# A change to a kernel

A Trainium2 kernel in raw Bass. Each change is traced through the code before it is run; then its result is given, and at the end why.

## The inputs

From the reference program:

~~~python
D_MODEL = 1024
BATCH = 1
SEQ = 256
DEPTH = 2
CHUNK = 64
N_META = 16
N_PAD = CHUNK - N_META
N_MIXERS = 2
RMS_EPS = 1e-6
L2_EPS = 1e-6
GDN_QK_HEADS = 8
GDN_V_HEADS = 16
GDN_HEAD_DIM = 128
GDN_CONV = 4
GDN_KEY_DIM = GDN_QK_HEADS * GDN_HEAD_DIM
GDN_VAL_DIM = GDN_V_HEADS * GDN_HEAD_DIM
GDN_QKV_DIM = 2 * GDN_KEY_DIM + GDN_VAL_DIM
GDN_IN = GDN_QKV_DIM + GDN_VAL_DIM + 2 * GDN_V_HEADS
ML_HEADS = 4
ML_QK_DIM = 128
ML_V_DIM = 256
ML_GATE_CAP = 15.0
ML_QK_TOT = ML_HEADS * ML_QK_DIM
ML_V_TOT = ML_HEADS * ML_V_DIM
ML_IN = 2 * ML_QK_TOT + 2 * ML_V_TOT + 2 * ML_HEADS
FFN_DIM = 2816
FFN_CONV = 3
N_GDN_LAYERS = (DEPTH + 1) // 2
N_ML_LAYERS = DEPTH // 2
DEPTH_2 = 1
MEM_LEN = 256
CHUNK_2 = 128
SG_GROUPS = 8
SG_GROUP_DIM = 64
SG_WIDTH = SG_GROUPS * SG_GROUP_DIM
MLA_HEADS = 8
MLA_NOPE = 64
MLA_ROPE = 32
MLA_V = 64
MLA_QK = MLA_NOPE + MLA_ROPE
MLA_Q_RANK = 384
MLA_KV_RANK = 256
MLA_WIDTH = MLA_HEADS * MLA_V
MEM_HEADS = 4
MEM_HEAD_DIM = 128
N_BRANCH = 3
def setup_inputs(seed=0):
    out = dict(first_inputs(seed))
    for name, value in second_inputs(seed + 1).items():
        if name != "x":
            out[name + "_2"] = value
    return out
def setup_inputs(seed=0):
    import zlib
    import numpy as np
    out = dict(_drawn_inputs(seed))
    spreads = {}
    factors = {'ffn_conv_b': 4.093,
     'ffn1_norm_2': 5.904,
     'mix_norm_2': 5.487,
     'b_gate_2': 8.0,
     'sg_ln_g_2': 22.352,
     'sg_ln_b_2': 47.763,
     'sg_b_2': 3.609,
     'mla_cq_norm_2': 8.0,
     'mla_ckv_norm_2': 8.0,
     'mla_q_norm_2': 8.0,
     'mla_k_norm_2': 8.0,
     'mem_norm_2': 8.0,
     'mem_q_norm_2': 8.0,
     'mem_k_norm_2': 8.0,
     'ffn2_norm_2': 6.057}
    for name, (base, spread) in spreads.items():
        noise = np.random.default_rng([zlib.crc32(name.encode()), seed]).standard_normal(out[name].shape)
        drawn = base * np.exp(spread * noise) if base else spread * noise
        out[name] = __import__('jax').numpy.asarray(drawn.astype(out[name].dtype))
    for name, factor in factors.items():
        out[name] = (out[name] * factor).astype(out[name].dtype)
    return out
~~~

## The kernel

This version passes the check below. Parts that the changes do not touch are left out, as marked.

~~~python
from contextlib import ExitStack
import numpy as np
import concourse.bass as bass
from concourse import mybir
F32 = mybir.dt.float32
F32R = mybir.dt.float32r
I32 = mybir.dt.int32
ALU = mybir.AluOpType
ACT = mybir.ActivationFunctionType
AX_X = mybir.AxisListType.X
P = 128
D = 1024
# ... lines 13 to 16 left out
TILES = [(0, META), (META, P), (META + P, P)]
# ... lines 18 to 21 left out
MLA_H, NOPE, ROPE, QK = 8, 64, 32, 96
# ... lines 23 to 64 left out
def plan():
    out, slab, product, part = {}, 0, 0, 0
# ... lines 67 to 89 left out
    at = 0
# ... lines 91 to 104 left out
class Steps:
# ... lines 106 to 114 left out
    def inc(self, ins, name, step=None):
        self.pos[name] = self.pos.get(name, 0) + 1
        if step is not None:
            key = (name, step)
            assert self.seen.get(key, self.pos[name]) == self.pos[name], key
            self.seen[key] = self.pos[name]
        self.seen[name] = max(self.seen.get(name, 0), self.pos[name])
        return ins.then_inc(self.sem(name), 1)
    def value(self, name, step, turn=0):
        per = self.counts.get(name, 1)
        at = per if step == "last" else self.counts.get((name, step), 1)
# ... lines 126 to 128 left out
    def at(self, name, step="last", turn=0):
        return self.sem(name), self.value(name, step, turn)
# ... lines 131 to 134 left out
def program(nc, x_t, meta_t, mem_t, positions, stream, consts, params, sg_w_t, sg_bias, out_t, counts):
    with ExitStack() as ctx:
# ... lines 137 to 141 left out
        S = Steps(make_sem, counts)
# ... lines 143 to 145 left out
        with nc.sbuf_tensor("w_spare", [P, 2 * SPLIT_SLOTS * SLOT], F32) as t:
            spare = t
# ... lines 148 to 158 left out
        work = sb("work", [P, WORK])
        ps = [ctx.enter_context(nc.psum_tensor(f"bank{i}", [P, 512], F32))[:, :] for i in range(8)]
# ... lines 161 to 163 left out
        def pm(name, col=0):
            at, _ = PARAM_COLS[name]
            return Pm[:, at + col:at + col + 1]
        def area(at, *shape, of=None):
            n = int(np.prod(shape))
            v = (work if of is None else of)[:, at:at + n]
            if len(shape) == 2:
                v = v.rearrange("p (a b) -> p a b", b=shape[1])
            if len(shape) == 3:
                v = v.rearrange("p (a b c) -> p a b c", b=shape[1], c=shape[2])
            return v
        ident, ones = cn("ident"), cn("ones")
# ... lines 176 to 179 left out
        x_in = [S.sem(f"x_in{half}") for half in range(2)]
        class Unit:
# ... lines 182 to 190 left out
            def bank(self, m=0):
                return ps[(self.ph.product0 + self.at + m) % BANKS]
            def free(self, ins, m=0):
                return ins.then_inc(bank_free[(self.ph.product0 + self.at + m) % BANKS], 1)
# ... lines 195 to 199 left out
        def split_slab(eng, which, s, ph=None, i=None):
# ... lines 201 to 204 left out
            if which == "hi":
# ... lines 206 to 208 left out
                eng.activation(w_hi[:, slot, 0:size], raw_w, ACT.Copy).then_inc(hi_done, 1)
            else:
                eng.wait_ge(hi_done, at(SLOTS, s + 1))
                eng.tensor_tensor(w_lo[:, slot, 0:size], raw_w, w_hi[:, slot, 0:size].bitcast(F32), ALU.subtract).then_inc(lo_done, 1)
# ... lines 213 to 289 left out
        def stream_pe(pe, name, x, n, between=None, lead=0, after_block=None, after_lead=None):
            ph = PLAN[name]
            kb = ph.blocks // ph.parts
            def slab(j, i, looped):
# ... lines 294 to 301 left out
                for m in range(ph.parts):
# ... lines 303 to 309 left out
                    for k in range(kb):
                        at = (m * kb + k) * P
                        first, last = begins and k == 0, ends and k == kb - 1
# ... lines 313 to 351 left out
        A_HI, A_LO = (area(A_AT + i * DB * A_STEP, DB, A_STEP, of=work_r) for i in range(2))
        A2_HI, A2_LO = (area(A2_AT + i * DB * SEQ, DB, SEQ, of=work_r) for i in range(2))
        STEPS = 8
        def split_act(act, use, src, hi, blocks, n, ready=None):
            S.begin("x_hi")
            per = blocks // STEPS
            for i in range(STEPS):
                if ready is not None:
                    ready(per * i + per - 1)
                k = slice(per * i, per * i + per)
                S.inc(act.activation(hi[:, k, 0:n], src[:, k, 0:n], ACT.Copy), "x_hi", i)
        def split_dve(dve, use, src, hi, lo, blocks, n):
            S.begin("x_lo")
            per = blocks // STEPS
            for i in range(STEPS):
                k = slice(per * i, per * i + per)
                dve.wait_ge(*S.at("x_hi", i, use))
                S.inc(dve.tensor_tensor(lo[:, k, 0:n], src[:, k, 0:n], hi[:, k, 0:n].bitcast(F32), ALU.subtract), "x_lo", i)
# ... lines 370 to 389 left out
        def norm_act(act, use, src, blocks, n, width, ready=None, kind="norm", table=True):
# ... lines 391 to 399 left out
            S.inc(act.activation(rms_of[kind][:, 1, 0:n], stat[kind][:, 0:n], ACT.Sqrt, bias=bias, scale=1.0 / width), f"{kind}_act", "rms")
# ... lines 401 to 458 left out
        def rown_act(act, use, squares, n, rows, scale, eps, table=True):
# ... lines 460 to 466 left out
            S.inc(act.activation(rrow[0:rows, 1, 0:n], ps[5 if use == 3 else 4][0:rows, 0:n], ACT.Sqrt, bias=eps[0:rows, :], scale=scale), "rown_act", "root")
# ... lines 468 to 490 left out
        colv = sb("colv", [P, 3, 3, HV])
        colb = sb("colb", [P, 3, HV])
        bc = area(8704, 16, T)
        qn = area(8704 + 4352, 2, T)
        kn = area(8704 + 4896, 2, T)
        qd = area(8704 + 5440, 4, T)
        vs = area(8704 + 6528, 4, T)
        St = area(8704 + 7616, 4, P)
        St2 = area(8704 + 8128, 4, P)
# ... lines 500 to 516 stand in the diff
        kn0, qn0 = (sqw[:, 1024 + 128 * i:1024 + 128 * (i + 1)].rearrange("p (a b) -> p a b", b=META) for i in range(2))
        obc = area(8704, HV, T)
        osq = area(8704 + 16 * T, HV, T)
        zs = sqw[:, 0:4 * T].rearrange("p (a b) -> p a b", b=T)
        hid_hi, hid_lo = (area(i * FB * T, FB, T, of=work_r) for i in range(2))
        hid1_hi, hid1_lo = (area(i * FB * SEQ, FB, SEQ, of=work_r) for i in range(2))
        f_at = 2 * FB * T
        raw = [area(f_at + i * 2 * (T + 2), 2, T + 2) for i in range(2)]
        y_gu = [area(f_at + 4 * (T + 2) + i * 2 * T, 2, T) for i in range(2)]
# ... lines 526 to 533 left out
        Wt = [[area(14300 + 656 * h + at, T - t0) for t0, at in ((0, 0), (META, T), (META + P, T + 2 * P))] for h in range(ML_H)]
# ... lines 535 to 548 left out
        O_HI, O_LO = area(0, HV, T, of=work_r), area(8704 + 16 * T, HV, T, of=work_r)
        ML_HI, ML_LO = area(DB * T, DB, T, of=work_r), area(18108 + DB * T, DB, T, of=work_r)
# ... lines 551 to 560 left out
        def rows_log_act(act):
# ... lines 562 to 564 left out
            S.inc(act.activation(row[R_Y], row[R_Y], ACT.Exp, scale=-1.0), "rows_act")
# ... lines 566 to 568 left out
        def rows_sum_dve(dve):
# ... lines 570 to 575 left out
            for t0, c in TILES:
                S.inc(dve.tensor_tensor_scan(row[R_G][:, t0:t0 + c], row[R_Y][:, t0:t0 + c], row[R_X][:, t0:t0 + c], 0.0,
                                             ALU.mult, ALU.add), "rows_dve")
            S.own(dve, "rows_dve")
            for t0, c in TILES:
                S.inc(dve.tensor_scalar(row[R_EGL][:, t0:t0 + c], row[R_G][:, t0:t0 + c], row[R_G][:, t0 + c - 1:t0 + c], -1.0,
                                        ALU.subtract, ALU.mult), "rows_dve", "diff" if t0 == TILES[-1][0] else None)
# ... lines 583 to 590 left out
        def rows_pe(pe):
            pe.wait_ge(*S.at("rows_dve", "rows"))
            for c, (t0, n) in enumerate(TILES):
                for q, r in enumerate((R_BETA, R_G, R_EGL, R_NBEG)):
                    mm = pe.transpose(PSB[0:n, (c * 4 + q) * HV:(c * 4 + q + 1) * HV], row[r][:, t0:t0 + n], ident[0:HV, 0:HV])
            S.inc(mm, "rows_pe")
        def cols_dve(dve):
            dve.wait_ge(*S.at("rows_pe"))
            for c, (t0, n) in enumerate(TILES):
# ... lines 600 to 603 left out
        at, n = PARAM_COLS["gdn_conv"]
        gdn_taps = Pm[:, at:at + n].rearrange("p (b t) -> p b t", t=4)
        def qkv_act(act):
            def project(un):
# ... lines 608 to 610 left out
                act.activation(raw_c[:, un.j % 4, 3:T + 3], un.bank()[:, 0:T], ACT.Copy)
                un.free(act.activation(conv_y[:, un.j % 4, :], un.bank()[:, 0:T], ACT.Copy, scale=gdn_taps[:, un.u, 3:4]))
# ... lines 613 to 619 left out
            def beside(slab):
                if slab == 1:
                    rows_beta_act(act)
                elif slab == 2:
                    rows_log_act(act)
                elif slab == 5:
                    rows_exp_act(act)
                elif slab == 10:
                    first_decay_act(act)
                elif slab == 12:
                    rown_act(act, 0, [], T, 16, cn("l2_scale")[0:16, :], cn("l2_eps"), table=False)
            each_product(act, "gdn_qkv", 1, project, split="hi", late=silu, lag=2, between=beside)
        def qkv_dve(dve):
# ... lines 633 to 640 left out
            def beside(slab):
                if slab == 3:
                    rows_sum_dve(dve)
                elif slab == 6:
                    rows_last_dve(dve)
                elif slab == 8:
                    cols_dve(dve)
                elif slab == 9:
                    S.own(dve, "cols_dve")
                    first_diff_dve(dve)
                elif slab == 11:
                    first_decay_dve(dve)
                elif slab == 13:
                    rown_dve(dve, 0, T, 16)
                elif slab == 15:
                    first_keys_dve(dve)
            each_product(dve, "gdn_qkv", 1, body, split="lo", between=beside)
        def qkv_pe(pe, slab):
            if slab == 7:
                rows_pe(pe)
            if slab == 4:
                pe.wait_ge(consts_in, 16)
            for k in (2 * slab - 8, 2 * slab - 7) if 4 <= slab < 12 else ():
                pe.wait_ge(S.sem("rown_squares"), k + 1)
                mm = pe.matmul(ps[4][0:16, 0:T], cn("row_of", 15 - k, 16), sqh[:, k, :], start=(k == 0), stop=(k == 15))
                if k == 15:
# ... lines 667 to 672 stand in the diff
        def two(v):
            return v.unsqueeze(2).broadcast_to([v.shape[0], v.shape[1], 2, v.shape[-1]])
        def by2(v):
            return v.rearrange("p (a b) n -> p a b n", b=2)
        def over(v, n):
            return v.unsqueeze(1).broadcast_to([v.shape[0], n, v.shape[-1]])
        def down(v, n):
            return v.unsqueeze(2).broadcast_to([v.shape[0], v.shape[1], n])
        def first_pool(pool):
            inc = lambda ins, step=None: S.inc(ins, "first_pool", step)
# ... lines 683 to 693 left out
            fetch_gate_rows(pool, 0)
            fetch_norm_rows(pool, 0)
            for l in range(1, L0):
                if l == 1:
                    pool.wait_ge(*S.at("first_dve", "XT0"))
                else:
                    pool.wait_ge(*S.at("first_pe", f"Y{l - 1}"))
                inc(pool.tensor_tensor(c0["Am"], c0["A0T"], over(lvl[0:META, l, 0:META], HV), ALU.mult), f"Am{l}")
        def first_diff_dve(dve):
            dve.wait_ge(S.sem("first_rows_in"), 16)
            S.inc(dve.tensor_tensor(c0["dec"], bc0[0:META, 32:48, :], over(cn("causal")[0:META, 0:META], HV), ALU.add), "first_dve")
            S.own(dve, "first_dve")
            S.inc(dve.tensor_tensor(c0["dec"], c0["dec"], down(colv[0:META, 0, 1, :], META), ALU.subtract), "first_dve", "diff")
        def first_decay_dve(dve):
            dve.wait_ge(*S.at("first_act", "dec"))
# ... lines 709 to 715 left out
        def first_dve(dve):
            inc = lambda ins, step=None: S.inc(ins, "first_dve", step)
            own = lambda: S.own(dve, "first_dve")
            own()
            dve.wait_ge(*S.at("first_pe", "kq"))
            kk, kq = (ps[6][0:META, 128 * i:128 * (i + 1)].rearrange("p (a b) -> p a b", b=META) for i in range(2))
            inc(dve.tensor_tensor(by2(c0["A0T"]), two(kk), by2(c0["decb"]), ALU.mult))
            own()
            inc(dve.tensor_tensor(c0["Y"], c0["A0T"], over(lvl[0:META, 0, 0:META], HV), ALU.mult))
            own()
            inc(dve.tensor_tensor(c0["XT"], over(ident[0:META, 0:META], HV), c0["Y"], ALU.subtract), "XT0")
            inc(dve.tensor_tensor(by2(c0["attn"]), two(kq), by2(c0["dec"]), ALU.mult), "attn")
            def values(half):
                dve.wait_ge(*S.at("first_pe", f"vtok{half}"))
                for b in (2 * half, 2 * half + 1):
                    inc(dve.tensor_tensor(vb0[0:META, 4 * b:4 * b + 4, :], tile4(ps[2 + b][0:META, :]),
                                          down(colv[0:META, 0, 0, 4 * b:4 * b + 4], P), ALU.mult), "vb" if b == 3 else None)
            for l in range(1, L0):
                if l < L0 - 1:
                    dve.wait_ge(*S.at("first_pe", f"XX{l}"))
                    inc(dve.tensor_tensor(c0["X"], c0["X"], ps[7][0:META, 256:512].rearrange("p (a b) -> p a b", b=META), ALU.subtract))
                dve.wait_ge(*S.at("first_pe", f"XXT{l}"))
                inc(dve.tensor_tensor(c0["XT"], c0["XT"], ps[6][0:META, 256:512].rearrange("p (a b) -> p a b", b=META), ALU.subtract), f"XT{l}")
                if l == 1:
                    for b in range(2):
                        kt = two(tile4(ps[b][0:META, :]))
                        inc(dve.tensor_tensor(by2(ktl0[0:META, 8 * b:8 * b + 8, :]), kt, by2(down(colv[0:META, 0, 2, 8 * b:8 * b + 8], P)), ALU.mult),
                            "ktl" if b else None)
                    values(0)
                elif l == 2:
                    values(1)
            ahead_kn(dve, 0)
            ahead_diff(dve, 0)
            dve.wait_ge(*S.at("first_pe", "S"))
            for b in range(2):
                inc(dve.tensor_copy(St0[:, 4 * b:4 * b + 4, :], tile4(ps[b])), "S" if b else None)
        def first_decay_act(act):
            act.wait_ge(*S.at("first_dve", "diff"))
# ... lines 754 to 759 stand in the diff
                act.wait_ge(*S.at("first_pe", f"Y{l}"))
                inc(act.activation(c0["Y"], ps[7][0:META, 0:256].rearrange("p (a b) -> p a b", b=META), ACT.Copy), f"Y{l}")
            act.wait_ge(*S.at("first_pe", "vn"))
            for b in range(4):
                inc(act.activation(vb0[0:META, 4 * b:4 * b + 4, :], tile4(ps[2 + b][0:META, :]), ACT.Copy), "vn" if b == 3 else None)
            ahead_exp(act, 0)
            act.wait_ge(*S.at("first_pe", "S"))
            for b in (2, 3):
                inc(act.activation(St0[:, 4 * b:4 * b + 4, :], tile4(ps[b]), ACT.Copy), "S" if b == 3 else None)
            act.wait_ge(*S.at("first_pe", "o"))
            inc(act.activation(qkv[:, 16:32, 0:META], ps[6][:, 0:256].rearrange("p (a b) -> p a b", b=META), ACT.Copy), "o")
# ... lines 771 to 776 stand in the diff
                mm = pe.matmul(small(6, 0, 8 + h), kn0[:, h, :], qn0[:, h, :], start=True, stop=True)
            inc(mm, "kq")
            def keys():
                pe.wait_ge(*S.at("qkv_act", turn=31 + CONV_AHEAD))
                for h in range(HQ):
                    mm = pe.transpose(ps[h // 4][0:META, h % 4 * P:(h % 4 + 1) * P], kn0[:, h, :], ident)
                inc(mm, "ktok")
            def values(half):
                for h in range(8 * half, 8 * half + 8):
                    mm = pe.transpose(ps[2 + h // 4][0:META, h % 4 * P:(h % 4 + 1) * P], qkv[:, 16 + h, 0:META], ident)
                inc(mm, f"vtok{half}")
            pe.wait_ge(*S.at("first_dve", "XT0"))
            for h in range(HV):
                mm = pe.transpose(small(7, 1, h), c0["XT"][:, h, :], ident[0:META, 0:META])
            inc(mm, "X")
            for l in range(1, L0):
                pe.wait_ge(*S.at("first_pool", f"Am{l}"))
                if l == 1:
                    pe.wait_ge(*S.at("first_act", "X"))
                pe.wait_ge(*S.at("first_dve", f"XT{l - 1}"))
                for h in range(HV):
                    mm = pe.matmul(small(7, 0, h), c0["Am"][:, h, :], c0["X"][:, h, :], start=True, stop=True)
                inc(mm, f"Y{l}")
# ... lines 800 to 805 stand in the diff
                    for h in range(HV):
                        mm = pe.matmul(small(7, 1, h), c0["XT"][:, h, :], c0["Y"][:, h, :], start=True, stop=True)
                    inc(mm, f"XX{l}")
                if l == 1:
                    pe.wait_ge(*S.at("first_dve", "attn"))
                for h in range(HV):
                    mm = pe.matmul(small(6, 1, h), c0["Y"][:, h, :], c0["XT"][:, h, :], start=True, stop=True)
                inc(mm, f"XXT{l}")
                if l == 1:
                    values(0)
            pe.wait_ge(*S.at("first_dve", f"XT{L0 - 1}"))
            for h in range(HV):
                mm = pe.matmul(ps[2 + h // 4][0:META, h % 4 * P:(h % 4 + 1) * P], c0["XT"][:, h, :], vb0[0:META, h, :], start=True, stop=True)
            inc(mm, "vn")
            pe.wait_ge(*S.at("first_act", "vn"))
# ... lines 821 to 823 left out
            for h in range(HV):
                mm = pe.matmul(ps[6][:, h * META:(h + 1) * META], vb0[0:META, h, :], c0["attn"][:, h, :], start=True, stop=True)
            inc(mm, "o")
        def fetch_gate_rows(pool, t):
            pool.dma_start(bc[:, 4:16, :].rearrange("p (a b) t -> p a b t", b=4),
                           on_all(scratch, t * (4 * T) + 16 * T, (16 * T, 3), (T, 4), (1, T))).then_inc(S.sem("bc_in"), 16)
        def fetch_norm_rows(pool, t):
            pool.dma_start(bc[:, 0:4, :].rearrange("p (a b) t -> p a b t", b=2),
                           on_all(scratch, t * (2 * T), (8 * T, 2), (T, 2), (1, T))).then_inc(S.sem("bc_in"), 16)
        def ahead_kn(dve, t):
            S.begin("ahead_dve")
            dve.wait_ge(S.sem("bc_in"), t * 32 + 32)
            qk = work[:, 0:16 * T].rearrange("p (s g h t) -> p s g h t", s=2, h=2, t=T)
            S.inc(dve.tensor_tensor(qn, qk[:, 0, t, :, :], bc[:, 0:2, :], ALU.mult), "ahead_dve")
            S.inc(dve.tensor_tensor(kn, qk[:, 1, t, :, :], bc[:, 2:4, :], ALU.mult), "ahead_dve", "kn")
        def ahead_diff(dve, t):
            for c in (1, 2):
                t0, n = TILES[c]
                S.inc(dve.tensor_tensor(buf[c]["dec"], bc[:, 8:12, t0:t0 + n], over(cn("causal")[:, 0:P], 4), ALU.add), "ahead_dve")
            for c in (1, 2):
                S.own(dve, "ahead_dve", t)
                g_col = colv[:, c, 1, :].rearrange("p (g h) -> p g h", h=4)[:, t, :]
                S.inc(dve.tensor_tensor(buf[c]["dec"], buf[c]["dec"], down(g_col, P), ALU.subtract), "ahead_dve", f"diff{c}")
        def ahead_v(act, t):
            S.begin("ahead_act")
            v = work[:, 16 * T:32 * T].rearrange("p (g h t) -> p g h t", h=4, t=T)[:, t, :, META:T]
            S.inc(act.activation(vs[:, :, META:T], v, ACT.Copy), "ahead_act", "v")
        def ahead_exp(act, t):
            for c in (1, 2):
                act.wait_ge(*S.at("ahead_dve", f"diff{c}", t))
                S.inc(act.activation(buf[c]["dec"], buf[c]["dec"], ACT.Exp), "ahead_act", f"dec{c}")
        def ahead_beta(pool, t):
            S.begin("ahead_pool")
            for c in (1, 2):
# ... lines 858 to 884 stand in the diff
            own = lambda: S.own(dve, "scan_dve", g)
# ... lines 886 to 892 stand in the diff
                dve.wait_ge(*S.at("ahead_pool", f"decb{c}", g))
                inc(dve.tensor_tensor(by2(B["A0T"]), two(half(bank(c, 0), 0)), by2(B["decb"]), ALU.mult), f"A0T{c}")
                own()
                inc(dve.tensor_tensor(B["Y"], B["A0T"], over(lvl[:, 0, :], 4), ALU.mult))
                own()
                inc(dve.tensor_tensor(B["XT"], over(ident, 4), B["Y"], ALU.subtract), f"XT{c}.0")
            def attn(c):
                B = buf[c]
# ... lines 901 to 931 stand in the diff
        def group_act(act, g, last):
            inc = lambda ins, step=None: S.inc(ins, "scan_act", step)
# ... lines 934 to 960 stand in the diff
                inc(act.activation(buf[c]["X"], tile4(bank(c, 1)), ACT.Copy), f"vn{c}")
                if c == 1 and not last:
                    ahead_exp(act, g + 1)
                act.wait_ge(*S.at("scan_pe", f"o{c}", g))
                dst = work[:, 16 * T:32 * T].rearrange("p (g h t) -> p g h t", h=4, t=T)[:, g, :, t0:t0 + n]
                ins = act.activation(dst, tile4(bank(c, 2)), ACT.Copy)
                if c == 1:
                    inc(ins, "o1")
                else:
                    ins.then_inc(S.sem("group_out"), 1)
        def group_pe(pe, g):
            inc = lambda ins, step=None: S.inc(ins, "scan_pe", step)
# ... lines 973 to 978 stand in the diff
                t0, n = TILES[c]
                for h in range(2):
                    mm = pe.matmul(bank(c, 0)[:, col(h)], kn[:, h, t0:t0 + n], kn[:, h, t0:t0 + n], start=True, stop=True)
                inc(mm, f"kk{c}")
# ... lines 983 to 1038 stand in the diff
                B, state = buf[c], St if c == 1 else St2
                t0, n = TILES[c]
                pe.wait_ge(*S.at("scan_act", f"wT{c}", g))
                if c == 2:
# ... lines 1043 to 1049 stand in the diff
                    for h in H4:
                        mm = pe.matmul(bank(c, 3)[:, col(h)], B["ktl"][:, h, :], B["X"][:, h, :], start=True, stop=True)
                    inc(mm, "S")
                pe.wait_ge(*S.at("scan_pool", "qd", g))
                for h in H4:
                    pe.matmul(bank(c, 2)[:, col(h)], state[:, h, :], qd[:, h, t0:t0 + n], start=True, stop=False)
                    mm = pe.matmul(bank(c, 2)[:, col(h)], B["X"][:, h, :], B["attn"][:, h, :], start=False, stop=True)
                inc(mm, f"o{c}")
        GROUPS = 4
        def scan_pool(pool):
# ... lines 1060 to 1064 left out
        def scan_dve(dve):
# ... lines 1066 to 1069 left out
        def scan_act(act):
            act.preload_act_table(ACT.Exp)
            ahead_v(act, 0)
            first_act(act)
# ... lines 1074 to 1076 left out
        def scan_pe(pe):
            first_pe(pe)
            pe.wait_ge(*S.at("first_dve", "S"))
            pe.wait_ge(*S.at("first_act", "o"))
# ... lines 1081 to 1083 left out
        def scan_done(eng):
            eng.wait_ge(S.sem("group_out"), GROUPS + 1)
            eng.wait_ge(*S.at("scan_dve", "S", GROUPS - 1))
            eng.wait_ge(*S.at("scan_pool", turn=GROUPS - 1))
# ... lines 1088 to 1092 left out
        def gate_act(act):
# ... lines 1094 to 1097 left out
            def high(un):
# ... lines 1099 to 1101 left out
                ins = act.activation(O_HI[:, un.u, :], qkv[:, 16 + un.u, :], ACT.Copy)
                if un.u % 2:
                    S.inc(ins, "x_hi", un.u // 2)
            each_product(act, "gdn_z", 1, body, split="hi", late=high, lag=4, turns=0)
        def gate_dve(dve):
# ... lines 1107 to 1116 left out
            def low(pair):
                if pair == 0:
                    S.begin("x_lo")
                dve.wait_ge(*S.at("x_hi", pair, 2))
                k = slice(2 * pair, 2 * pair + 2)
                S.inc(dve.tensor_tensor(O_LO[:, k, :], qkv[:, 16 + 2 * pair:18 + 2 * pair, :], O_HI[:, k, :].bitcast(F32), ALU.subtract), "x_lo", pair)
# ... lines 1123 to 1125 left out
        def evac_mix_act(act, name, n):
            def body(un):
                un.ready(act)
                square(act, un.j, un.bank()[:, 0:n], n)
                un.free(act.activation(mix[:, un.j, 0:n], un.bank()[:, 0:n], ACT.Copy))
# ... lines 1131 to 1140 left out
        def conv_up_act(act, layer):
            taps, bias = ffn_params(layer)
            w = FED[layer]
            def project(un):
# ... lines 1145 to 1147 left out
                for m in range(2):
                    un.was_read(act, m)
                    S.inc(act.activation(y_gu[p2][:, m, 0:w], raw[p2][:, m, 2:w + 2], ACT.Identity, bias=bias[:, un.u, m:m + 1],
                                         scale=taps[:, un.u, m, 2:3]), "up_tap", m)
# ... lines 1152 to 1181 left out
        def conv_up_pool(pool, layer):
            w, hi, lo = FED[layer], (hid_hi, hid1_hi)[layer], (hid_lo, hid1_lo)[layer]
            def body(un):
# ... lines 1185 to 1192 left out
                S.inc(pool.tensor_tensor(lo[:, un.u, :], h, hi[:, un.u, :].bitcast(F32), ALU.subtract), "up_pool")
            each_product(pool, f"up{layer}", 2, body)
        MG = Unit(PLAN["ml_gates"], 1, 0, 0, 0)
        def ml_rows_act(act):
            inc = lambda ins, step=None: S.inc(ins, "mlr_act", step)
# ... lines 1198 to 1302 left out
        def ml_values_pe(pe, c):
            t0, n = TILES[c]
# ... lines 1305 to 1310 left out
        def ml_values_act(act, c):
            t0, n = TILES[c]
# ... lines 1313 to 1393 left out
        def ml_dve(dve):
# ... lines 1395 to 1411 left out
            def scale(h):
# ... lines 1413 to 1587 left out
        def sg_pool(pool):
            pool.dma_start(Wsg, sg_w_t).then_inc(S.sem("sg_in"), 16)
            for half in range(2):
                pool.dma_start(sg_bt[64 * half:64 * half + 64, :, :],
                               bass.AP(sg_bias.tensor, half * P, [[0, 64], [2 * P, 4], [1, P]])).then_inc(S.sem("sg_in"), 16)
# ... lines 1593 to 1630 left out
        def sg_tok_act(act):
            for c in range(2):
                act.wait_ge(*S.at("sg_pe", f"tok{c}"))
# ... lines 1634 to 1669 left out
        turned = [cqT[:, 0:2, :], ckvT]
# ... lines 1671 to 1799 left out
        def scores_pe(pe, h):
            causal, rows, part, q, k, v, _ = head(h)
            if causal and h % 2 == 0:
                pe.wait_ge(*S.at("mla_dve", f"heads{h // 2}"))
# ... lines 1804 to 1835 left out
        def softmax_dve(dve, h):
# ... lines 1837 to 1839 left out
            scale, end, st = rows ** -0.5, part[1][1], soft[:, h % 2]
# ... lines 1841 to 1857 left out
        def exp_act(act, h):
            causal, rows, part, q, k, v, _ = head(h)
            scale, st = rows ** -0.5, soft[:, h % 2]
# ... lines 1861 to 1966 left out
        def _(sp):
            sp.dma_start(hs[:, :, 0:META], meta_t.rearrange("(k p) t -> p k t", p=P)).then_inc(S.sem("meta_in"), 16)
            for half in range(2):
                rows = slice(half * D // 2, (half + 1) * D // 2)
                sp.dma_start(hs[:, half * DB // 2:(half + 1) * DB // 2, META:T],
                             x_t[rows, :].rearrange("(k p) t -> p k t", p=P)).then_inc(x_in[half], 16)
# ... lines 1973 to 2112 left out
        def _(dve):
# ... lines 2114 to 2138 left out
            for half in range(2):
                dve.wait_ge(x_in[half], 16)
# ... lines 2141 to 2328 left out
        for at, src in places:
# ... lines 2330 to 2371 left out
def const_layout():
# ... lines 2373 to 2375 left out
        at, n = CONST_COLS[name]
# ... lines 2377 to 2390 left out
    half = ROPE // 2
# ... lines 2392 to 2411 left out
        at, n = PARAM_COLS[name]
# ... lines 2413 to 2458 left out
~~~

## The check

Each version is built for the chip and then run in the instruction-level simulator with its race detector on. The run must end, and the outputs must be finite and agree with the reference within bounds. A version can fail by a data race, a semaphore race, a deadlock, NaN or inf, wrong values, a read of memory that it has not written, or a refusal by the build. The simulator fills memory that was never written with NaN and refuses most reads of bytes that still belong to an earlier tile.

## Change 1, to the kernel above

~~~diff
--- before.py
+++ after.py
@@ -500,17 +500,19 @@
         par0 = 8704 + 8704
         mixw = mix[:, :, :].rearrange("p a b -> p (a b)")
         sqw = sq[:, :, :].rearrange("p a b -> p (a b)")
-        names = ["vb", "nkbe", "ktl", "A0T", "attn", "X", "XT", "Am"]
+        names = ["vb", "nkbe", "ktl", "A0T", "attn", "X", "XT", "wT"]
         def tile4(v):
             return v.rearrange("p (a b) -> p a b", b=P)
         buf = {2: {n: area(par0 + 512 * i, 4, P) for i, n in enumerate(names)},
                1: {n: tile4(mixw[:, 512 * i:512 * (i + 1)]) if i < 4 else tile4(sqw[:, 512 * (i - 4):512 * (i - 3)])
                    for i, n in enumerate(names)}}
         St0 = area(0, HV, P, of=spare)
+        low_masks = area(2048, 5, P // 2, of=spare)
         bc0 = sqw[:, 0:64 * META].rearrange("p (a b) -> p a b", b=META)
         for i, n in enumerate(("Y", "decb", "dec")):
             for c in (1, 2):
                 buf[c][n] = area(3072 + 1024 * i + 512 * (c - 1), 4, P, of=spare)
+        Yc = {c: buf[c]["Y"].rearrange("p a b -> p (a b)")[:, 0:256].rearrange("p (a b) -> p a b", b=64) for c in (1, 2)}
         vb0, ktl0 = (area(par0 + 2048 * i, HV, P) for i in range(2))
         c0 = {n: mixw[0:META, 256 * i:256 * (i + 1)].rearrange("p (a b) -> p a b", b=META)
               for i, n in enumerate(("dec", "decb", "A0T", "attn", "X", "XT", "Am", "Y"))}
@@ -667,6 +669,17 @@
                     S.begin("rown_pe")
                     S.inc(mm, "rown_pe", "sums")
         L0, L1 = 4, 7
+        TOP = L1 - 1
+        def even(v, l):
+            return v.rearrange("p (n two s) -> p n two s", two=2, s=1 << l)[:, :, 0, :]
+        def odd(v, l):
+            return v.rearrange("p (n two s) -> p n two s", two=2, s=1 << l)[:, :, 1, :]
+        def even4(v, l):
+            return v.rearrange("p h (n two s) -> p h n two s", two=2, s=1 << l)[:, :, :, 0, :]
+        def odd4(v, l):
+            return v.rearrange("p h (n two s) -> p h n two s", two=2, s=1 << l)[:, :, :, 1, :]
+        def blocks4(v, l):
+            return v.rearrange("p (h n s) -> p h n s", h=4, s=1 << l)
         lvl = cn("level").rearrange("p (l b) -> p l b", b=P)
         def bank(c, i):
             return ps[4 * (c % 2) + i]
@@ -754,6 +767,8 @@
             S.inc(act.activation(c0["dec"], c0["dec"], ACT.Exp), "first_act", "dec")
         def first_act(act):
             inc = lambda ins, step=None: S.inc(ins, "first_act", step)
+            act.wait_ge(*S.at("first_pe", "masks"))
+            inc(act.activation(low_masks, ps[5][:, 0:320].rearrange("p (a b) -> p a b", b=64), ACT.Copy), "masks")
             act.wait_ge(*S.at("first_pe", "X"))
             inc(act.activation(c0["X"], ps[7][0:META, 256:512].rearrange("p (a b) -> p a b", b=META), ACT.Copy), "X")
             for l in range(1, L0):
@@ -771,6 +786,9 @@
         def first_pe(pe):
             inc = lambda ins, step=None: S.inc(ins, "first_pe", step)
             small = lambda b, half, h: ps[b][0:META, 256 * half + h * META:256 * half + (h + 1) * META]
+            for l in range(1, TOP):
+                mm = pe.matmul(ps[5][:, (l - 1) * 64:l * 64], lvl[:, l, :], even(ident, l), start=True, stop=True)
+            inc(mm, "masks")
             pe.wait_ge(*S.at("first_dve", "kn"))
             for h in range(HQ):
                 pe.matmul(small(6, 0, h), kn0[:, h, :], kn0[:, h, :], start=True, stop=True)
@@ -800,6 +818,7 @@
                 if l == 1:
                     keys()
                 elif l == 2:
+                    pe.wait_ge(*S.at("first_act", "masks"))
                     values(1)
                 pe.wait_ge(*S.at("first_act", f"Y{l}"))
                 if l < L0 - 1:
@@ -858,27 +877,18 @@
                 t0, n = TILES[c]
                 pool.wait_ge(*S.at("ahead_act", f"dec{c}", t))
                 S.inc(pool.tensor_tensor(buf[c]["decb"], buf[c]["dec"], bc[:, 4:8, t0:t0 + n], ALU.mult), "ahead_pool", f"decb{c}")
-        CHUNKS, TOP = (1, 2), L1 - 1
+        CHUNKS = (1, 2)
+        half = lambda v, i: tile4(v)[:, 2 * i:2 * i + 2, :]
+        packed = lambda v: v[:, 0:4 * 64].rearrange("p (h n) -> p h n", n=64)
         def group_pool(pool, g, last):
             inc = lambda ins, step=None: S.inc(ins, "scan_pool", step)
             S.begin("scan_pool")
-            def on_level(c, l):
-                B = buf[c]
-                inc(pool.tensor_tensor(B["Am"], B["A0T"], over(lvl[:, l, :], 4), ALU.mult), f"Am{c}.{l}")
-            for c in CHUNKS:
-                pool.wait_ge(*S.at("scan_dve", f"A0T{c}", g))
-                on_level(c, 1)
             inc(pool.tensor_tensor(by2(qd[:, :, META:T]), two(qn[:, :, META:T]), by2(bc[:, 12:16, META:T]), ALU.mult), "qd")
-            for l in range(2, L1):
-                for c in CHUNKS:
-                    pool.wait_ge(*S.at("scan_pe", f"Y{c}.{l - 1}", g))
-                    on_level(c, l)
-                if l == 3 and not last:
-                    pool.wait_ge(*S.at("scan_dve", "decayed", g))
-                    pool.wait_ge(*S.at("scan_pool", "qd", g))
-                    fetch_gate_rows(pool, g + 1)
-                    fetch_norm_rows(pool, g + 1)
             if not last:
+                pool.wait_ge(*S.at("scan_dve", "decayed", g))
+                pool.wait_ge(*S.at("scan_pool", "qd", g))
+                fetch_gate_rows(pool, g + 1)
+                fetch_norm_rows(pool, g + 1)
                 ahead_beta(pool, g + 1)
         def group_dve(dve, g, last):
             inc = lambda ins, step=None: S.inc(ins, "scan_dve", step)
@@ -886,7 +896,6 @@
             S.begin("scan_dve")
             cv = colv[:, :, :, :].rearrange("p c q (g h) -> p c q g h", h=4)
             cb = colb[:, :, :].rearrange("p c (g h) -> p c g h", h=4)
-            half = lambda v, i: tile4(v)[:, 2 * i:2 * i + 2, :]
             for c in CHUNKS:
                 B = buf[c]
                 dve.wait_ge(*S.at("scan_pe", f"kk{c}", g))
@@ -901,31 +910,38 @@
                 inc(dve.tensor_tensor(by2(B["attn"]), two(half(bank(c, 3), 0)), by2(B["dec"]), ALU.mult))
             def keys(c, name, scale):
                 inc(dve.tensor_tensor(by2(buf[c][name]), two(half(bank(c, 3), 1)), by2(down(scale, P)), ALU.mult), f"{name}{c}")
-            for l in range(1, L1):
+            def below(c, l):
+                dve.wait_ge(*S.at("scan_pe", f"Y{c}.{l}", g))
+                inc(dve.tensor_tensor(Yc[c], packed(bank(c, 0)), over(low_masks[:, l - 1, :], 4), ALU.mult), f"Y{c}.{l}")
+            def update(c, l):
+                B = buf[c]
+                dve.wait_ge(*S.at("scan_pe", f"XX{c}.{l}", g))
+                inc(dve.tensor_tensor(even4(B["X"], l), even4(B["X"], l), blocks4(bank(c, 2)[:, 0:256], l), ALU.subtract), f"X{c}.{l}")
+            for l in range(1, TOP):
                 for c in CHUNKS:
-                    B = buf[c]
-                    dve.wait_ge(*S.at("scan_pe", f"XXT{c}.{l}", g))
-                    for pair in range(2):
-                        heads = slice(2 * pair, 2 * pair + 2)
-                        inc(dve.tensor_tensor(B["XT"][:, heads, :], B["XT"][:, heads, :], half(bank(c, 2), pair), ALU.subtract),
-                            f"XT{c}.{l}" if pair else f"XT{c}.{l} pair")
+                    if l == 1:
+                        dve.wait_ge(*S.at("scan_act", f"X{c}", g))
+                    below(c, l)
                 if l == 1:
-                    attn(1)
-                    attn(2)
-                elif l == 2:
                     inc(dve.tensor_copy(St, St0[:, :, :].rearrange("p (g h) n -> p g h n", h=4)[:, g, :, :]))
                     own()
                     last_token = TILES[1][0] + P - 1
                     inc(dve.tensor_tensor(St2, St, bc[:, 12:16, last_token:last_token + 1].broadcast_to([P, 4, P]), ALU.mult), "decayed")
-                elif l == 3:
+                for c in CHUNKS:
+                    update(c, l)
+                if l in (2, 3, 4):
                     for c in CHUNKS:
-                        keys(c, "nkbe", cb[:, c, g, :])
-                elif l == 4:
-                    for c in CHUNKS:
-                        keys(c, "ktl", cv[:, c, 2, g, :])
-                    if not last:
-                        ahead_kn(dve, g + 1)
+                        if l == 2:
+                            attn(c)
+                        else:
+                            keys(c, *(("nkbe", cb[:, c, g, :]) if l == 3 else ("ktl", cv[:, c, 2, g, :])))
+            for c in CHUNKS:
+                B = buf[c]
+                dve.wait_ge(*S.at("scan_pe", f"XX{c}.{TOP}", g))
+                dve.wait_ge(*S.at("scan_act", f"XT{c}.{TOP - 1}", g))
+                inc(dve.tensor_tensor(B["XT"][0:64, :, 64:P], B["XT"][0:64, :, 64:P], packed(bank(c, 2))[0:64], ALU.subtract), f"XT{c}.{TOP}")
             if not last:
+                ahead_kn(dve, g + 1)
                 ahead_diff(dve, g + 1)
             dve.wait_ge(*S.at("scan_pe", "S", g))
             inc(dve.tensor_tensor(St2, St2, tile4(bank(1, 3)), ALU.add), "S")
@@ -934,27 +950,25 @@
             S.begin("scan_act")
             cv = colv[:, :, :, :].rearrange("p c q (g h) -> p c q g h", h=4)
             for c in CHUNKS:
-                B = buf[c]
-                act.wait_ge(*S.at("scan_pe", f"tok{c}", g))
-                for h in range(4):
-                    ins = act.activation(B["vb"][:, h, :], bank(c, 1)[:, h * P:(h + 1) * P], ACT.Copy, scale=cv[:, c, 0, g, h:h + 1])
-                inc(ins, f"vb{c}")
                 act.wait_ge(*S.at("scan_pe", f"X{c}", g))
-                inc(act.activation(B["X"], tile4(bank(c, 2)), ACT.Copy), f"X{c}")
-                act.wait_ge(*S.at("scan_pe", f"Y{c}.1", g))
-                inc(act.activation(buf[c]["Y"], tile4(bank(c, 0)), ACT.Copy), f"Y{c}.1")
-            for l in range(1, L1):
-                for c in CHUNKS if l > 1 else ():
-                    act.wait_ge(*S.at("scan_pe", f"Y{c}.{l}", g))
-                    inc(act.activation(buf[c]["Y"], tile4(bank(c, 0)), ACT.Copy), f"Y{c}.{l}")
-                for c in CHUNKS if l < TOP else ():
-                    act.wait_ge(*S.at("scan_pe", f"X{c}.{l}", g))
-                    inc(act.activation(buf[c]["X"], tile4(bank(c, 1)), ACT.Copy), f"X{c}.{l}")
+                inc(act.activation(buf[c]["X"], tile4(bank(c, 2)), ACT.Copy), f"X{c}")
+            for l in range(1, TOP):
+                for c in CHUNKS:
+                    act.wait_ge(*S.at("scan_pe", f"XT{c}.{l}", g))
+                    inc(act.activation(odd4(buf[c]["XT"], l), blocks4(bank(c, 2)[:, 256:512], l), ACT.Copy), f"XT{c}.{l}")
+                if l == 1:
+                    for c in CHUNKS:
+                        for h in range(4):
+                            ins = act.activation(buf[c]["vb"][:, h, :], bank(c, 1)[:, h * P:(h + 1) * P], ACT.Copy, scale=cv[:, c, 0, g, h:h + 1])
+                        inc(ins, f"vb{c}")
                 if l == 3 and not last:
                     ahead_v(act, g + 1)
             for c in CHUNKS:
+                act.wait_ge(*S.at("scan_pe", f"Y{c}.{TOP}", g))
+                inc(act.activation(Yc[c], packed(bank(c, 0)), ACT.Copy), f"Y{c}.{TOP}")
+            for c in CHUNKS:
                 act.wait_ge(*S.at("scan_pe", f"wT{c}", g))
-                inc(act.activation(buf[c]["Am"], tile4(bank(c, 0)), ACT.Copy), f"wT{c}")
+                inc(act.activation(buf[c]["wT"], tile4(bank(c, 0)), ACT.Copy), f"wT{c}")
             for c in CHUNKS:
                 t0, n = TILES[c]
                 act.wait_ge(*S.at("scan_pe", f"vn{c}", g))
@@ -973,6 +987,7 @@
             S.begin("scan_pe")
             H4 = range(4)
             col = lambda h: slice(h * P, (h + 1) * P)
+            side = lambda h: slice(h * 64, (h + 1) * 64)
             pe.wait_ge(*S.at("ahead_dve", "kn", g))
             pe.wait_ge(*S.at("ahead_act", "v", g))
             for c in CHUNKS:
@@ -983,56 +998,51 @@
             for c in CHUNKS:
                 t0, n = TILES[c]
                 for h in H4:
-                    mm = pe.transpose(bank(c, 1)[:, col(h)], vs[:, h, t0:t0 + n], ident)
-                inc(mm, f"tok{c}")
+                    pe.transpose(bank(c, 1)[:, col(h)], vs[:, h, t0:t0 + n], ident)
                 for h in range(2):
                     pe.matmul(bank(c, 3)[:, col(h)], kn[:, h, t0:t0 + n], qn[:, h, t0:t0 + n], start=True, stop=True)
                     pe.transpose(bank(c, 3)[:, col(2 + h)], kn[:, h, t0:t0 + n], ident)
             pe.wait_ge(S.sem("group_out"), g + 1)
-            def first_turned(c):
+            for c in CHUNKS:
                 pe.wait_ge(*S.at("scan_dve", f"XT{c}.0", g))
                 for h in H4:
                     mm = pe.transpose(bank(c, 2)[:, col(h)], buf[c]["XT"][:, h, :], ident)
                 inc(mm, f"X{c}")
-            def level_by_x(c, l):
+            def below(c, l):
                 B = buf[c]
-                pe.wait_ge(*S.at("scan_pool", f"Am{c}.{l}", g))
-                pe.wait_ge(*S.at("scan_act", f"X{c}" if l == 1 else f"X{c}.{l - 1}", g))
+                pe.wait_ge(*(S.at("scan_act", f"X{c}", g) if l == 1 else S.at("scan_dve", f"X{c}.{l - 1}", g)))
                 for h in H4:
-                    mm = pe.matmul(bank(c, 0)[:, col(h)], B["Am"][:, h, :], B["X"][:, h, :], start=True, stop=True)
+                    mm = pe.matmul(bank(c, 0)[:, side(h)], B["A0T"][:, h, :], even(B["X"][:, h, :], l), start=True, stop=True)
                 inc(mm, f"Y{c}.{l}")
+            def turned(c, l):
+                for h in H4:
+                    mm = pe.matmul(bank(c, 2)[:, 256 + 64 * h:256 + 64 * (h + 1)], buf[c]["X"][:, h, :], odd(ident, l), start=True, stop=True)
+                inc(mm, f"XT{c}.{l}")
             def product(c, l):
                 B = buf[c]
-                pe.wait_ge(*S.at("scan_act", f"Y{c}.{l}", g))
-                pe.wait_ge(*S.at("scan_dve", f"XT{c}.{l - 1}", g))
+                pe.wait_ge(*S.at("scan_dve", f"Y{c}.{l}", g))
+                if l > 1:
+                    pe.wait_ge(*S.at("scan_act", f"XT{c}.{l - 1}", g))
                 for h in H4:
-                    mm = pe.matmul(bank(c, 2)[:, col(h)], B["Y"][:, h, :], B["XT"][:, h, :], start=True, stop=True)
-                inc(mm, f"XXT{c}.{l}")
-            def turned(c, l):
+                    mm = pe.matmul(bank(c, 2)[:, side(h)], B["XT"][:, h, :], Yc[c][:, h, :], start=True, stop=True)
+                inc(mm, f"XX{c}.{l}")
+            for l in range(1, L1):
+                for c in CHUNKS:
+                    below(c, l)
+                    if l > 1:
+                        turned(c, l - 1)
+                for c in CHUNKS if l < TOP else ():
+                    product(c, l)
+            for c in CHUNKS:
+                B = buf[c]
+                pe.wait_ge(*S.at("scan_act", f"XT{c}.{TOP - 1}", g))
+                pe.wait_ge(*S.at("scan_act", f"Y{c}.{TOP}", g))
                 for h in H4:
-                    if h % 2 == 0:
-                        pe.wait_ge(*S.at("scan_dve", f"XT{c}.{l}" if h else f"XT{c}.{l} pair", g))
-                    mm = pe.transpose(bank(c, 1)[:, col(h)], buf[c]["XT"][:, h, :], ident)
-                inc(mm, f"X{c}.{l}")
-            first_turned(1)
-            level_by_x(1, 1)
-            first_turned(2)
-            product(1, 1)
-            level_by_x(2, 1)
-            turned(1, 1)
-            product(2, 1)
-            turned(2, 1)
-            for l in range(2, L1):
-                for c in CHUNKS:
-                    level_by_x(c, l)
-                for c in CHUNKS:
-                    product(c, l)
-                for c in CHUNKS if l < TOP else ():
-                    turned(c, l)
+                    mm = pe.matmul(bank(c, 2)[0:64, side(h)], Yc[c][:, h, :], B["XT"][:, h, 64:P], start=True, stop=True)
+                inc(mm, f"XX{c}.{TOP}")
             for c in CHUNKS:
+                pe.wait_ge(*S.at("scan_dve", f"XT{c}.{TOP}", g))
                 for h in H4:
-                    if h % 2 == 0:
-                        pe.wait_ge(*S.at("scan_dve", f"XT{c}.{TOP}" if h else f"XT{c}.{TOP} pair", g))
                     mm = pe.matmul(bank(c, 0)[:, col(h)], buf[c]["nkbe"][:, h, :], buf[c]["XT"][:, h, :], start=True, stop=True)
                 inc(mm, f"wT{c}")
             for c in CHUNKS:
@@ -1043,7 +1053,7 @@
                     pe.wait_ge(*S.at("scan_dve", "S", g))
                 for h in H4:
                     pe.matmul(bank(c, 1)[:, col(h)], B["XT"][:, h, :], B["vb"][:, h, :], start=True, stop=False)
-                    mm = pe.matmul(bank(c, 1)[:, col(h)], B["Am"][:, h, :], state[:, h, :], start=False, stop=True)
+                    mm = pe.matmul(bank(c, 1)[:, col(h)], B["wT"][:, h, :], state[:, h, :], start=False, stop=True)
                 inc(mm, f"vn{c}")
                 pe.wait_ge(*S.at("scan_act", f"vn{c}", g))
                 if c == 1:
~~~

### Trace

1. Hunks in order.
   - Names: `"Am"` becomes `"wT"`, same slot. New `low_masks` at spare 2048..2367 and `Yc`, the first 256 columns of `Y`.
   - Helpers `even`, `odd`, `even4`, `odd4`, `blocks4`; `TOP` moves up.
   - `first_act` and `first_pe`: five mask products into `ps[5][:, 0:320]`, an ACT copy to `low_masks`, and a PE wait before `values(1)`.
   - `group_pool`: all `Am` work goes, with its waits on `A0T{c}` and `Y{c}.{l-1}`. `qd` becomes the first instruction, and the fetches follow.
   - `group_dve`: `below` and `update` work on X; the XT subtraction remains only at TOP; `ahead_kn` moves to the end.
   - `group_act`: X once, odd columns of XT per level, `vb` at l = 1, Y only at TOP.
   - `group_pe`: `tok` increment gone; `below`, `turned`, `product`; a 64-row product at TOP; `wT` used in `vn`.

2. Masks. `pe.matmul(ps[5][:, (l - 1) * 64:l * 64], lvl[:, l, :], even(ident, l), ...)` for l = 1..5 gives the even columns of the transposed level mask. Five times 64 is 320 columns, 1280 of the bank's 2048 bytes. Can `values(1)`, which writes `ps[4]` and `ps[5]`, overtake the ACT read? `pe.wait_ge(*S.at("first_act", "masks"))` precedes it, and ACT performs that copy at the head of `first_act`. Whether `PSB` and the `BANKS` products reach bank 5 is in lines left out.

3. `low_masks` bytes. St0 has 16·128 = 2048 columns, so it ends at 2047; `Y` starts at 3072; 2048..2367 is free among the printed users of `spare`. If the weight slots share these bytes, the ACT write still waits for a PE product issued behind the qkv products, and PE matmuls complete in order. The first DVE read follows a scan_pe increment that PE makes after its wait on the ACT mask copy. Ordered.

4. Mathematics. Level l: `below` forms A0Tᵀ·X on even columns, and the mask keeps the odd block's rows. `product` forms XTᵀ·Y = X·Y, and `update` subtracts it from the even columns of X. At l = 1, s = 2: `even4` is [128, 4, 32, 2] and `blocks4` of 256 columns is [128, 4, 32, 2]. At l = 3 both are [128, 4, 8, 8]; at l = 5, [128, 4, 2, 32]. Three free dimensions match those `by2` already produces. `turned` gives XT's odd columns from X.
   At TOP, Y is unmasked. Do its rows 0..63 spoil the result? The product contracts with `B["XT"][:, h, 64:P]`, whose rows 0..63 are still zero there, so finite values times zero vanish. The arithmetic stands.

5. Bank (c,2). X fills 512 columns and ACT copies it; `below(c,1)` waits on that copy. `product(c,l)` writes 0..255, DVE reads it, and `below(c,l+1)` waits for `X{c}.{l}` before `turned(c,l)` writes 256..511. ACT then reads that half, and `product(c,l+1)` waits for `XT{c}.{l}`. PE, DVE and ACT therefore take turns on the bank. The TOP product waits for `XT{c}.5`; `o{c}` comes after DVE's `XT{c}.6`.

6. Banks (c,0) and (c,1). Y of each level is read by DVE before `X{c}.{l}`, which the next `below` awaits. At TOP, PE waits for ACT's `Y{c}.6`, and `wT` follows. The token transposes lost their own increment; does ACT read them early for `vb`? ACT first waits for `XT{c}.1` of both chunks, increments from later PE matmuls, and the Trainium skill's tensor-engine page states that matmuls complete in program order. `vn` overwrites bank (c,1) only after ACT's `wT{c}`, behind `vb`. Nothing loose.

7. Moved `ahead_kn`. It waits on `bc_in`, whose fetch waits for `decayed` (DVE, l = 1) and for `qd`. Pool reaches the fetch without needing the later DVE work, so no cycle forms. `kn` and `qn` are rewritten after PE's uses of `kn` and Pool's use of `qn`. `bc` is overwritten only after `decayed`, the last DVE reader. Closed.

8. Now the removed Pool waits. Before, `pool.wait_ge(*S.at("scan_dve", f"A0T{c}", g))` stood ahead of `qd`. `A0T{c}` of group g needs `kk{c}` of g, which PE issues after every matmul of group g−1. That held back this write:
   `pool.tensor_tensor(by2(qd[:, :, META:T]), ...)`.
   Which reader needs protection? In group g−1, PE runs `pe.matmul(bank(c, 2)[:, col(h)], state[:, h, :], qd[:, h, t0:t0 + n], ...)` for c = 1, then c = 2. `qd` is a single area, `area(8704 + 5440, 4, T)`, with no second slot.

9. What orders Pool's write in group 1 against those reads in group 0? Pool's last action in group 0 is `ahead_beta(pool, 1)`, which waits for `ahead_act` `dec1` and `dec2` at turn 1. ACT produces both in `ahead_exp(act, g + 1)`, called under `if c == 1 and not last`, directly after the `vn1` copy and before `act.wait_ge(*S.at("scan_pe", f"o{c}", g))`. Their DVE inputs come from `ahead_diff`, placed before DVE's wait on `S`.
   So the chain is: PE `vn1`, ACT `vn1` and dec1, dec2, Pool decb1, decb2, Pool `qd` of group 1. None of it includes `o1` or `o2`. On the other side, PE needs ACT `vn1`, runs `o1`, needs DVE `S`, runs `vn2`, needs ACT `vn2`, and only then reads `qd` for c = 2.

10. Could another edge close it? PE's `pe.wait_ge(*S.at("scan_pool", "qd", g))` guards only the read after the write of the same group; group 0's value is already met. `fetch_gate_rows` waits on `decayed`, far earlier. `group_out` is awaited by PE and at `scan_done`, not by Pool in any printed line. Lines 1060 to 1064 of `scan_pool` are left out; the printed `group_pool` begins at `S.begin("scan_pool")` and then `qd`.
   The write covers columns META..T, exactly the two chunks PE reads. Groups 1, 2 and 3 all meet this. In the first trip (g = 0) no earlier reader exists.

11. Remaining places. `decb` of the next group is written after `dec`, itself behind DVE's A0T use. `wT` is written by ACT before its `vn` read, by `scan_act` `wT{c}`. `attn`, `nkbe` and `ktl` are DVE writes ahead of `XT{c}.6`, which PE awaits. `scan_pool` now has one increment per turn, and `scan_done` takes its count from `counts`. Matmul operands with a split free dimension have 64 elements against 64 output columns; the 64-row output starts at partition 0.

12. Weighing. The certain fault on the printed lines is Pool's overwrite of `qd` for group g+1, unordered against PE's `o1` and `o2` reads of group g. It exists on every schedule as a missing order. Wrong values could follow if `o2` reads the new `qd`, but the race detector should object first. No deadlock or shape fault was found ahead of it. The forecast is a data race on `qd` in SBUF; the main doubt is an unseen wait in `scan_pool`.

Verdict before the run: it fails with a data race (chance of passing: 6 in 100).

### Result

The version failed with a data race.

~~~text
RaceCondition: Single-core race (core 0)
WRITE(work) without proper synchronization with prior op READ(work) which is PE instruction #1228, but this WRITE is only synchronized with PE instructions through #1223.
Prior Instruction I-8416 :  PE Matmult wait:S[scan_pool]>=R[PE_tmp_8124] out=[dt.float32@bank6_set:[[512, 128], [1, 128]]] in=[dt.float32@work_set+14160:[[23552, 128], [1, 128]], dt.float32@work_set+16320:[[23552, 128], [1, 128]]] start_tensor_calc=True stop_tensor_calc=False tile_size=(128, 128) tile_position=(0, 0) 
Current Instruction I-577 :  PL TensorTensor out=[dt.float32@work_set+14160:[[23552, 128], [272, 4], [1, 256]]] in=[dt.float32@work_set+13072:[[23552, 128], [272, 2], [0, 2], [1, 256]], dt.float32@work_set+11984:[[23552, 128], [272, 4], [1, 256]]] op=AluOpType.mult  update:S[scan_pool]++1
~~~

## Trying a fix

Steps 8 and 9 found this. Offset 14160 is `qd` at column META; the prior read, PE #1228 on bank6, opens `o1`. The synchronised #1223 ends `vn1`, since four `S` matmuls intervene. Pool's write needs the previous group's `o2`, which follows `o1` on PE.

~~~diff
--- before.py
+++ after.py
@@ -884,4 +884,6 @@
             inc = lambda ins, step=None: S.inc(ins, "scan_pool", step)
             S.begin("scan_pool")
+            if g > 0:
+                pool.wait_ge(*S.at("scan_pe", "o2", g - 1))
             inc(pool.tensor_tensor(by2(qd[:, :, META:T]), two(qn[:, :, META:T]), by2(bc[:, 12:16, META:T]), ALU.mult), "qd")
             if not last:
~~~

The `o2` increment comes from the last matmul that reads `qd` in group g−1, and PE finishes matmuls in order, so both chunks are covered. PE reaches it without the next `qd`, so no cycle forms; group 0 needs no wait. No increment is added and `counts` stay the same. The remaining risk is a later race or a numerical miss that this stop hid, in groups 1 to 3 or after the scan. Chance of passing: 84 in 100.

The patched version was refused by the build.

~~~text
ValueError: Cannot take boolean of RuntimeValue at compile time! Try & or | instead
  line 2000, in program: @block.gpsimd
  line 2003, in _: scan_pool(pool)
  line 1075, in scan_pool: group_pool(pool, g, False)
  line 886, in group_pool: if g > 0:
~~~

### A second try, on top of the first

The run shows that the first patch fell short: the cause of the race stands untested, because the build refused the form of the cure. `g` is a RuntimeValue in the call `group_pool(pool, g, False)`, so Python cannot evaluate `if g > 0`. Only waits whose turn is computed from `g` can be emitted there, as the printed `S.at("scan_dve", "decayed", g)` does. The repair still has to put the `o2` reads of group g−1 before the next `qd` write, without a branch. PE issues `kk1` of group g after every matmul of group g−1, and DVE waits for `kk1` before `A0T1`. A Pool wait on `A0T1` of g supplies that edge, valid for g = 0 too. It restores one of the waits that change 1 removed with `on_level`, and avoids a turn of −1.

~~~diff
--- before.py
+++ after.py
@@ -884,6 +884,5 @@
             inc = lambda ins, step=None: S.inc(ins, "scan_pool", step)
             S.begin("scan_pool")
-            if g > 0:
-                pool.wait_ge(*S.at("scan_pe", "o2", g - 1))
+            pool.wait_ge(*S.at("scan_dve", "A0T1", g))
             inc(pool.tensor_tensor(by2(qd[:, :, META:T]), two(qn[:, :, META:T]), by2(bc[:, 12:16, META:T]), ALU.mult), "qd")
             if not last:
~~~

The wait uses a step name and turn form that the passing kernel used. `A0T1` needs `kk1` and `decb1` of the same group; Pool has issued `decb1` in `ahead_beta` before this, and PE asks for `qd` only at the outputs, so no cycle forms. Matmul order carries the edge from `o2` of g−1 through `kk1`. Counts are unchanged. What remains is a second race or wrong values that the first stop hid. Chance of passing: 86 in 100.

The patched version passed the check.

The last run bears out that a Pool wait on `A0T1` of group g orders `qd` behind `o1` and `o2`; the patched version was not run on a chip. It cures the fault, giving up the overlap of `qd` with `kk1` and DVE's `A0T1`. "Only waits whose turn is computed from `g`" goes too far: the refusal concerns a Python boolean, not the form of a wait, and an `o2` wait at turn `g - 1` without the branch was not tried. The first try's sentence that the `o2` increment comes from the last matmul that reads `qd` is false: it is on the matmul of `X` and `attn` that directly follows that read, so it still comes after it. For group 0, `ahead_beta` first was a guess at left-out lines.

## Why change 1 failed

Rule (from the message and the code): Pool may rewrite `qd`, one area without a second slot, only after an increment that follows PE's last read of it. Before the change, the waits on `A0T{c}` ahead of `qd` supplied that order.

A chip could be harmed too: the Trainium skill's overview calls unsynchronised concurrent access to the same memory a real hazard, and `o2` additionally waits for DVE `S` and ACT `vn2`. The wrong values themselves were not run.

The trace in hindsight. The forecast was right, and steps 8 and 9 decided it. Recounting the 2048..2367 columns of `low_masks`, the 320 mask columns and the `even4` shapes for l = 1, 3 and 5 agrees with the code.

Step 2 left whether `PSB` and the `BANKS` products reach bank 5, and step 3 the weight slots, to lines not printed; step 10 left a possible wait in `scan_pool` open. The message settles that last doubt. Since the patched version passes with only the `A0T1` wait added, the check found no fault in the masks, the moved `ahead_kn` or the token transposes. The trace named no second fault, and none showed.

To carry over. When a change deletes waits, alone or together with instructions, take each surviving write behind them to a reused buffer and check that what remains, directly or through other engines, still orders it after the last read of the contents that it overwrites.
